# Start-up rework: first weight loads, token preparation and the split schedule of the first projection

A Trainium2 kernel in Tile, reviewed for correctness before it was run.

## The reference

~~~python
import jax, jax.numpy as jnp
from jax import lax
import numpy as np
D_MODEL = 2048
BATCH = 1
SEQ = 256
DEPTH = 1
N_META = 16
POOL_WIDTH = D_MODEL // 2
POOL_WINDOWS = (2, 4, 8, 16)
N_POOL_GROUPS = len(POOL_WINDOWS)
POOL_GROUP_DIM = POOL_WIDTH // N_POOL_GROUPS
CONV_WIDTH = D_MODEL // 2
CONV_KERNEL = 31
D_FF = 4 * D_MODEL
IN_COLS = POOL_WIDTH + 2 * CONV_WIDTH + 2 * D_MODEL
RMS_EPS = 1e-6
LN_EPS = 1e-5
kernel_name = "hybrid_pool_conformer_gated_block"
def rms_norm(x, g):
    xf = x.astype(jnp.float32)
    y = xf * lax.rsqrt(jnp.mean(xf * xf, axis=-1, keepdims=True) + RMS_EPS)
    return (y * g.astype(jnp.float32)).astype(x.dtype)
def layer_norm(x, g, b):
    xf = x.astype(jnp.float32)
    mu = jnp.mean(xf, axis=-1, keepdims=True)
    var = jnp.mean(jnp.square(xf - mu), axis=-1, keepdims=True)
    y = (xf - mu) * lax.rsqrt(var + LN_EPS)
    return (y * g.astype(jnp.float32) + b.astype(jnp.float32)).astype(x.dtype)
def causal_multiscale_pool(z, w_grp, scale):
    B, L, _ = z.shape
    zf = z.astype(jnp.float32).reshape(B, L, N_POOL_GROUPS, POOL_GROUP_DIM)
    cs = jnp.cumsum(zf, axis=1)
    pos = jnp.arange(L)
    means = []
    for g, w in enumerate(POOL_WINDOWS):
        csg = cs[:, :, g]
        lag = jnp.pad(csg[:, : L - w], ((0, 0), (w, 0), (0, 0)))
        cnt = jnp.minimum(pos + 1, w).astype(jnp.float32)[None, :, None]
        means.append((csg - lag) / cnt)
    pooled = jnp.stack(means, axis=2)
    d = (pooled - zf).astype(z.dtype)
    y = jnp.einsum('blgc,gcd->blgd', d, w_grp).reshape(B, L, POOL_WIDTH)
    return y * scale
def conformer_conv(v, gate, w_dw, b_dw, ln_g, ln_b):
    a = v * jax.nn.sigmoid(gate)
    c = lax.conv_general_dilated(
        a, w_dw[:, None, :], window_strides=(1,),
        padding=[(CONV_KERNEL - 1, 0)],
        dimension_numbers=('NWC', 'WIO', 'NWC'),
        feature_group_count=CONV_WIDTH) + b_dw
    return jax.nn.silu(layer_norm(c, ln_g, ln_b))
def setup_inputs(seed: int = 0) -> dict:
    key = jax.random.key(seed)
    ks = jax.random.split(key, 24)
    f32 = jnp.float32
    n = lambda k, shape, s: jax.random.normal(k, shape, f32) * s
    gain = lambda k, shape: 1.0 + 0.05 * jax.random.normal(k, shape, f32)
    return {
        "x": jax.random.normal(ks[0], (BATCH, SEQ, D_MODEL), f32),
        "meta": n(ks[1], (N_META, D_MODEL), 1.0),
        "g_pre_mix": gain(ks[2], (DEPTH, D_MODEL)),
        "w_in": n(ks[3], (DEPTH, D_MODEL, IN_COLS), D_MODEL ** -0.5),
        "w_pool_grp": n(ks[4], (DEPTH, N_POOL_GROUPS, POOL_GROUP_DIM, POOL_GROUP_DIM), POOL_GROUP_DIM ** -0.5),
        "pool_scale": gain(ks[5], (DEPTH, POOL_WIDTH)),
        "w_pool_out": n(ks[6], (DEPTH, POOL_WIDTH, D_MODEL), POOL_WIDTH ** -0.5),
        "w_dw": n(ks[7], (DEPTH, CONV_KERNEL, CONV_WIDTH), CONV_KERNEL ** -0.5),
        "b_dw": n(ks[8], (DEPTH, CONV_WIDTH), 0.02),
        "conv_ln_g": gain(ks[9], (DEPTH, CONV_WIDTH)),
        "conv_ln_b": n(ks[10], (DEPTH, CONV_WIDTH), 0.02),
        "w_conv_out": n(ks[11], (DEPTH, CONV_WIDTH, D_MODEL), CONV_WIDTH ** -0.5),
        "w_o": n(ks[12], (DEPTH, D_MODEL, D_MODEL), D_MODEL ** -0.5),
        "g_post_mix": gain(ks[13], (DEPTH, D_MODEL)),
        "g_pre_mlp": gain(ks[14], (DEPTH, D_MODEL)),
        "w_up": n(ks[15], (DEPTH, D_MODEL, D_FF), D_MODEL ** -0.5),
        "w_down": n(ks[16], (DEPTH, D_FF, D_MODEL), D_FF ** -0.5),
        "g_post_mlp": gain(ks[17], (DEPTH, D_MODEL)),
    }
def reference(x, meta, g_pre_mix, w_in, w_pool_grp, pool_scale, w_pool_out,
              w_dw, b_dw, conv_ln_g, conv_ln_b, w_conv_out, w_o, g_post_mix,
              g_pre_mlp, w_up, w_down, g_post_mlp):
    B = x.shape[0]
    meta_b = jnp.broadcast_to(meta[None].astype(x.dtype), (B, N_META, D_MODEL))
    h = jnp.concatenate([meta_b, x], axis=1)
    splits = np.cumsum([POOL_WIDTH, CONV_WIDTH, CONV_WIDTH, D_MODEL]).tolist()
    for l in range(DEPTH):
        u = rms_norm(h, g_pre_mix[l])
        proj = u @ w_in[l]
        z_pool, v_conv, g_conv, gate_a, gate_b = jnp.split(proj, splits, axis=-1)
        y_a = causal_multiscale_pool(z_pool, w_pool_grp[l], pool_scale[l]) @ w_pool_out[l]
        y_b = conformer_conv(v_conv, g_conv, w_dw[l], b_dw[l],
                             conv_ln_g[l], conv_ln_b[l]) @ w_conv_out[l]
        m = jax.nn.sigmoid(gate_a) * y_a + jax.nn.sigmoid(gate_b) * y_b
        h = h + rms_norm(m @ w_o[l], g_post_mix[l])
        u = rms_norm(h, g_pre_mlp[l])
        f = jnp.square(jax.nn.relu(u @ w_up[l])) @ w_down[l]
        h = h + rms_norm(f, g_post_mlp[l])
    return h[:, N_META:]
_drawn_inputs = setup_inputs
def setup_inputs(seed=0):
    import zlib
    import numpy as np
    out = dict(_drawn_inputs(seed))
    spreads = {}
    factors = {'b_dw': 3.682, 'conv_ln_b': 6.905}
    for name, (base, spread) in spreads.items():
        noise = np.random.default_rng([zlib.crc32(name.encode()), seed]).standard_normal(out[name].shape)
        drawn = base * np.exp(spread * noise) if base else spread * noise
        out[name] = __import__('jax').numpy.asarray(drawn.astype(out[name].dtype))
    for name, factor in factors.items():
        out[name] = (out[name] * factor).astype(out[name].dtype)
    return out
~~~

## The kernel before

This version passed the check below.

Parts that the change does not touch are left out, as marked.

~~~python
from contextlib import ExitStack
import concourse.bass as bass
import concourse.tile as tile
from concourse import mybir
from concourse.masks import make_identity
from concourse._compat import with_exitstack
F32 = mybir.dt.float32
F32R = mybir.dt.float32r
AF = mybir.ActivationFunctionType
ALU = mybir.AluOpType
PSUM = bass.MemoryType.PSUM
P = 128
CK = 4
CW = 512
RMS_EPS = 1e-6
LN_EPS = 1e-5
class Plan:
    HOP = 0.15
    FIXED = ("PE", "SP")
    def __init__(self):
        self.work = []
        self.writer = {}
# ... lines 23 to 40 left out
    def order(self):
# ... lines 42 to 51 left out
        for i in reversed(range(n)):
            _, cost, _, _, late = self.work[i]
            for a in after[i]:
                due[i] = min(due[i], due[a] - cost - late - self.HOP)
        missing = [len(w[3]) for w in self.work]
        free_at = [0.0] * n
        clock = {w[0]: 0.0 for w in self.work}
        queue = {e: [i for i in range(n) if self.work[i][0] == e] for e in clock}
        start = [0.0] * n
        def begin(i):
            return max(clock[self.work[i][0]], free_at[i])
        for _ in range(n):
            best = None
            for e, q in queue.items():
                can = [i for i in (q[:1] if e in self.FIXED else q) if not missing[i]]
                if not can:
                    continue
                first = min(begin(i) for i in can)
                i = min((i for i in can if begin(i) <= first + self.HOP), key=lambda i: (due[i], i))
                if best is None or begin(i) < begin(best):
                    best = i
            e, cost, _, _, late = self.work[best]
            start[best] = begin(best)
            clock[e] = start[best] + cost
            queue[e].remove(best)
            for a in after[best]:
                free_at[a] = max(free_at[a], clock[e] + late + self.HOP)
                missing[a] -= 1
        self.start = start
# ... lines 81 to 85 left out
def hybrid_block(ctx: ExitStack, tc: tile.TileContext, ins: dict, out: bass.AP):
# ... lines 87 to 89 left out
    T, D = x.shape
    M = meta.shape[0]
    L = M + T
    NT = T // P
    KD = D // P
    w_in = ins["w_in"][0]
    w_grp = ins["w_pool_grp"][0]
    NG, GD, _ = w_grp.shape
# ... lines 98 to 103 left out
    TAPS, CC = w_dw.shape
    PW = NG * GD
    KP = PW // P
    KC = CC // P
    FF = w_up.shape[1]
    PAD = TAPS - 1 - M
    assert PAD >= 0 and KP == KC == 8
    const = ctx.enter_context(tc.tile_pool(name="const", bufs=1))
    big = ctx.enter_context(tc.tile_pool(name="big", bufs=1))
    raws = ctx.enter_context(tc.tile_pool(name="raws", bufs=3))
    parts = ctx.enter_context(tc.tile_pool(name="parts", bufs=1))
    tmp = ctx.enter_context(tc.tile_pool(name="tmp", bufs=2))
    psA = ctx.enter_context(tc.tile_pool(name="psA", bufs=6, space=PSUM))
    psB = ctx.enter_context(tc.tile_pool(name="psB", bufs=2, space=PSUM))
    def f32(ap):
        return ap.bitcast(F32)
    def acc_tile(name):
        return psA.tile([P, CW], F32, tag="acc", name=name)
    def misc_tile(name):
        return psB.tile([P, CW], F32, tag="misc", name=name)
# ... lines 124 to 126 left out
    LATER = (0, None)
    FETCH = (0, late)
# ... lines 129 to 132 left out
    def drain(us=None):
        credit["us"] += us or 0.0
        while pending and (us is None or credit["us"] >= pending[0][0]):
# ... lines 136 to 145 left out
            elif f is None and us is not None:
                break
        credit["us"] = min(credit["us"], pending[0][0]) if pending else 0.0
    def columns(w, k0, nk, c0, shape=(CK, CW)):
        ck, cw = shape
        return [(w[(k0 + kc) * P:(k0 + kc + ck) * P, c0:c0 + cw]
                 .rearrange("(k p) c -> p k c", p=P), shape) for kc in range(0, nk, ck)]
    NB = D // CW
    G0 = PW + 2 * CC
    HALF = (2 * CK, CW // 2)
    HALF_CW = CW // 2
# ... lines 157 to 164 left out
        stream += columns(w_in, 0, KD, G0 + n * CW)
    stream.append((w_grp.rearrange("g (k p) c -> p (g k) c", p=P), (NG * GD // P, GD)))
    for w, nk in ((w_pool_out, KP), (w_conv_out, KC)):
        for n in range(NB):
            stream += columns(w, 0, nk, n * CW)
    for n in range(NB):
        stream += columns(w_o, 0, KD, n * CW)
    spare = {len(stream) + 1: "s0", len(stream) + 2: "s1"}
    PF = 2 * CW
    NP = FF // PF
    standing_chunks.update(range(len(stream), len(stream) + NB + 2))
    stream += columns(w_up, 0, KD, 0)
    stream += columns(w_up, 0, KD, CW, HALF)
    FIRST = KD // HALF[0]
    opened = []
    at = {"n": 0}
    LINE = 16
    PLACES = {n: (2, 1) for n in standing_chunks}
    KEYS = [f"{tag}{b}" for tag in ("lo", "hi") for b in range(3)]
    ready = {}
    def part_room(key, name):
        return parts.tile([P, CK * CW + 3 * LINE], F32R, tag=key, name=name)
    for key in KEYS:
        ready[key] = part_room(key, f"{key[:2]}_{key[2]}")
    def part_tile(tag, n):
        key = f"{tag}{n % 3}"
        room = ready.pop(key) if key in ready else part_room(key, f"{tag}_{n}")
        place = PLACES.get(n, (1, 1))[("hi", "lo").index(tag)]
        shift = (place - 1 - 3 * KEYS.index(key)) % 4 * LINE
        return room[:, shift:shift + CK * CW]
    def open_chunk(queues=(nc.sync,) * 4):
        n = at["n"]
        at["n"] += 1
        src, (rows, width) = stream[n]
        raw = raws.tile([P, CK * CW], F32, tag="raw", name=f"raw_{n}")
        if n in spare:
            both = big.tile([P, 2, CK * CW], F32R, tag=spare[n], name=f"parts_{n}")
            hi, lo = both[:, 0, :], both[:, 1, :]
        else:
            hi, lo = part_tile("hi", n), part_tile("lo", n)
        raw, hi, lo = (t.rearrange("p (k c) -> p k c", k=rows) for t in (raw, hi, lo))
        pieces = rows if n < FIRST + 1 else 1
        k = rows // pieces
        loads = 4 if n < FIRST else 1
        for i in range(loads):
            sl = slice(i * rows // loads, (i + 1) * rows // loads)
            queues[i].dma_start(raw[:, sl, :], src[:, sl, :])
        def high(sl):
            nc.scalar.copy(hi[:, sl, :], raw[:, sl, :])
        def low(sl):
            nc.vector.tensor_sub(lo[:, sl, :], raw[:, sl, :], f32(hi[:, sl, :]))
        def piece(i):
            def f():
                sl = slice(i * k, (i + 1) * k)
                high(sl)
                low(sl)
            return f
        todo = [piece(i) for i in range(pieces)]
        if n in spare:
            todo = [lambda: high(slice(0, rows)), lambda: low(slice(0, rows))]
        opened.append((hi, lo, todo))
    def split_pieces(c):
        while opened[c][2]:
            opened[c][2].pop(0)()
    def fetch(ahead=2):
        for c in range(ahead + 1):
            if c == len(opened) and at["n"] < len(stream):
                open_chunk()
            if c < len(opened):
                split_pieces(c)
        flush()
        return opened.pop(0)[:2]
    ident = const.tile([P, P], F32, name="ident")
    make_identity(nc, ident)
    ones = const.tile([P, P], F32, name="ones")
    nc.gpsimd.memset(ones, 1.0)
    warm = const.tile([P, 1], F32, name="warm")
    def warm_up(func):
        nc.scalar.activation(warm, ones[:, 0:1], func)
    const.tile([P, 3 * LINE], F32, name="shift")
    x_in = big.tile([P, NT, D], F32, tag="k8", bufs=2, name="x_in")
    m_in = big.tile([M, D], F32, tag="a", name="m_in")
    xv = x.rearrange("(t p) d -> p t d", p=P)
    XB = D // CW
    cols, n_cols = {}, 0
    for name in ("g_pre_mix", "pool_scale", "b_dw", "conv_ln_g", "conv_ln_b", "g_pre_mlp"):
        cols[name] = n_cols
        n_cols += ins[name].shape[1] // P
    vecs = const.tile([P, n_cols], F32, name="vecs")
    def load_rows(queue, *names):
        rows = tmp.tile([48, P], F32, tag="g", name=f"rows_{names[0]}")
        n = 0
        for name in names:
            v = ins[name][0].rearrange("(k p) -> k p", p=P)
            queue.dma_start(rows[n:n + v.shape[0], :], v)
            n += v.shape[0]
        return rows, n, names[0]
    def rows_to_columns(rows, n, name):
        pv = misc_tile(f"pv_{name}")
        nc.tensor.transpose(pv[:, :n], rows[:n, :], ident[:n, :n])
        nc.vector.tensor_copy(vecs[:, cols[name]:cols[name] + n], pv[:, :n])
    def col(name, k):
        return vecs[:, cols[name] + k:cols[name] + k + 1]
    def load_x(queue, b, ts=slice(0, NT)):
        sl = slice(b * CW, (b + 1) * CW)
        queue.dma_start(x_in[:, ts, sl], xv[:, ts, sl])
    nc.sync.dma_start(m_in, meta)
    pre_rows = load_rows(nc.scalar, "g_pre_mix")
    for t, queue in enumerate((nc.sync, nc.scalar)):
        load_x(queue, 0, slice(t, t + 1))
    open_chunk((nc.scalar, nc.sync, nc.sync, nc.sync))
    load_x(nc.scalar, 1)
    load_x(nc.sync, 2)
    open_chunk()
    load_x(nc.sync, 3)
    other_rows = load_rows(nc.gpsimd, "pool_scale", "b_dw", "conv_ln_g", "conv_ln_b", "g_pre_mlp")
    taps_in = big.tile([TAPS, CC], F32, tag="c", name="taps_in")
    nc.gpsimd.dma_start(taps_in, w_dw)
    ssq = const.tile([P, NT + 1, XB], F32, name="ssq")
    nc.gpsimd.memset(ssq, 1.0)
    warm_up(AF.Sqrt)
    idle = misc_tile("idle")
    def keep_warm(n):
        for _ in range(n):
            nc.tensor.transpose(idle[:, :P], ident, ident)
    keep_warm(14)
    rows_to_columns(*pre_rows)
    u = big.tile([P, KD, 2, -(-L // (4 * LINE)) * 4 * LINE], F32R, tag="um", name="u")[:, :, :, :L]
    def meta_tokens():
        pt = misc_tile("xm")[:, :KD * M].rearrange("p (k m) -> p k m", k=KD)
        for k in range(KD):
            nc.tensor.transpose(pt[:, k, :], m_in[:, k * P:(k + 1) * P], ident[:M, :M])
        mg = tmp.tile([P, KD, M], F32, tag="v", bufs=5, name="mg")
        g = vecs[:, cols["g_pre_mix"]:cols["g_pre_mix"] + KD]
        nc.vector.tensor_mul(mg, pt, g[:, :, None].broadcast_to([P, KD, M]))
        nc.scalar.copy(u[:, :, 0, :M], mg)
        nc.vector.tensor_sub(u[:, :, 1, :M], mg, f32(u[:, :, 0, :M]))
    meta_tokens()
    keep_warm(2)
    def x_tile(k):
        pt = acc_tile(f"xt_{k}")[:, :T]
        sl = slice(k * P, (k + 1) * P)
        for t in range(NT):
            nc.tensor.transpose(pt[:, t * P:(t + 1) * P], x_in[:, t, sl], ident)
        nc.scalar.activation(u[:, k, 0, M:], pt, AF.Copy, scale=col("g_pre_mix", k))
        nc.vector.scalar_tensor_tensor(
            u[:, k, 1, M:], pt, col("g_pre_mix", k), f32(u[:, k, 0, M:]),
            op0=ALU.mult, op1=ALU.subtract)
    def sq_tile(b, t):
        sl = slice(b * CW, (b + 1) * CW)
        junk = tmp.tile([P, CW], F32, tag="junk", bufs=1, name=f"sqx_{b}_{t}")
        src, n = (x_in[:, t, sl], P) if t < NT else (m_in[:, sl], M)
        nc.scalar.activation(junk[:n, :], src, AF.Square, accum_out=ssq[:n, t, b:b + 1])
    def rsqrt(r, q, var):
        nc.vector.reciprocal(r, q)
        nc.vector.tensor_mul(q, r, r)
        nc.vector.tensor_mul(q, q, var)
        nc.vector.tensor_scalar(q, q, -0.5, 1.5, op0=ALU.mult, op1=ALU.add)
        nc.vector.tensor_mul(r, r, q)
    rb = const.tile([P, L], F32, name="rb")
    sc = {}
    def scale_roots():
        tot = tmp.tile([P, NT + 1], F32, tag="tot", name="tot0")
        nc.vector.reduce_sum(tot, ssq, axis=mybir.AxisListType.X)
        nc.vector.tensor_scalar(tot, tot, 1.0 / D, RMS_EPS, op0=ALU.mult, op1=ALU.add)
        sc["r"] = r = const.tile([P, NT + 1], F32, name="r_in")
        q = tmp.tile([P, NT + 1], F32, tag="rs", bufs=1, name="rs_q_in")
        nc.scalar.activation(q, tot, AF.Sqrt)
        warm_up(AF.Sigmoid)
        rsqrt(r, q, tot)
        sc["diag"] = []
        for t in range(NT + 1):
            n = P if t < NT else M
            dg = tmp.tile([P, P], F32, tag="v", bufs=5, name=f"diag_{t}")
            nc.vector.tensor_scalar_mul(dg[:n, :n], ident[:n, :n], r[:n, t:t + 1])
            sc["diag"].append(dg)
    def scale_rows():
# ... lines 342 to 345 left out
        nc.vector.tensor_copy(rb, pb[:, :L])
    def mm3(acc, hi, lo, act, k, cs, first, last):
        off = act.shape[3] - acc.shape[1]
        for n, (w, a) in enumerate(((hi, 0), (hi, 1), (lo, 0))):
            nc.tensor.matmul(acc, w[:, k[0], cs], act[:, k[1], a, off:],
                             start=first and n == 0, stop=last and n == 2)
    def mm2_high(acc, hi, act, k, cs, start, ts=slice(0, T), stop=False):
        off = act.shape[3] - T
        nc.tensor.matmul(acc.rearrange("p (a t) -> p a t", a=2)[:, :, ts], hi[:, k[0], cs],
                         act[:, k[1], :, off + ts.start:off + ts.stop], start=start, stop=stop,
                         skip_group_check=True)
    def mm2_low(acc, lo, act, k, cs, stop=False):
        off = act.shape[3] - T
        nc.tensor.matmul(acc[:, :T], lo[:, k[0], cs], act[:, k[1], 0, off:],
                         start=False, stop=stop, skip_group_check=True)
    def mm2(acc, hi, lo, act, k, cs, first, last):
        mm2_high(acc, hi, act, k, cs, first, stop=last)
        mm2_low(acc, lo, act, k, cs, stop=last)
    def acc_tiles(name, n=CW // P):
        return [acc_tile(f"acc_{name}_{j}") for j in range(n)]
    def project(act, nk, evac, name, mm=mm2, width=CW, shape=HALF, fill=0.0):
        ck, cw = shape
        accs = [acc[:, :width] for acc in acc_tiles(name, cw // P)]
        for kc in range(nk // ck):
            hi, lo = fetch()
            for j, acc in enumerate(accs):
                for k in range(ck):
                    kk = kc * ck + k
                    mm(acc, hi, lo, act, (k, kk), slice(j * P, (j + 1) * P), kk == 0, kk == nk - 1)
                if kc == nk // ck - 1:
                    flush(1)
# ... lines 377 to 379 left out
    def halves(acc, name):
        t = tmp.tile([P, T], F32, tag="v", bufs=5, name=f"half_{name}")
        nc.scalar.copy(t, acc[:, :T])
        s = tmp.tile([P, T], F32, tag="v", bufs=5, name=f"sum_{name}")
        nc.vector.tensor_add(s, t, acc[:, T:])
        return s
    def split(dst, k, src):
        def f():
            nc.scalar.copy(dst[:, k, 0, :], src)
            nc.vector.tensor_sub(dst[:, k, 1, :], src, f32(dst[:, k, 0, :]))
        late.append(f)
    taps = const.tile([P, KC, TAPS], F32, name="taps")
    conv = {}
    gv = []
    def conv_tile(q):
        def first():
            nc.scalar.activation(conv["c"][:, q, :], conv["a"][:, q, 0:T], AF.Identity,
                                 scale=taps[:, q, 0:1], bias=col("b_dw", q))
        def tap(i):
# ... lines 399 to 402 left out
            return f
        return [(0, first)] + [(0.39, tap(i)) for i in range(1, TAPS)]
    def evac_v(j, acc):
        v = tmp.tile([P, L], F32, tag="v", bufs=5, name=f"v_{j}")
        nc.vector.tensor_mul(v, acc[:, :L], rb)
        gv.append(v)
    def evac_g(j0):
        def f(j, acc):
            q = j0 + j
            g = tmp.tile([P, L], F32, tag="g", name=f"g_{q}")
            nc.vector.tensor_mul(g, acc[:, :L], rb)
            def gated():
                nc.scalar.activation(g, g, AF.Sigmoid)
                nc.vector.tensor_mul(conv["a"][:, q, PAD:], gv.pop(0), g)
                pending.extend(conv_tile(q))
            late.append(gated)
        return f
    def pieces_to(n):
        while first["split"] < min(n, (FIRST + 1) * HALF[0]):
            c = first["split"] // HALF[0]
            if c == at["n"]:
                open_chunk()
            opened[c][2].pop(0)()
            first["split"] += 1
    first = {"split": 0}
    accs = [acc[:, :L] for acc in acc_tiles("v0", HALF_CW // P)]
    squares = [(b, t) for b in range(XB) for t in range(NT + 1)]
    LEAD = 4
    for k in range(-LEAD, KD):
        if k < 0:
            x_tile(k + LEAD)
        pieces_to(k + LEAD + 1 + max(k, 0) * 8 // KD)
        if k < 0:
            continue
        if k >= HALF[0] and k % 2:
            sq_tile(*squares.pop(0))
        for j, acc in enumerate(accs):
            mm3(acc, *opened[k // HALF[0]][:2], u, (k % HALF[0], k), slice(j * P, (j + 1) * P),
                k == 0, k == KD - 1)
        if k % 2:
            for kx in range(k + LEAD - 1, min(k + LEAD + 1, KD)):
                x_tile(kx)
    del opened[:FIRST]
    def after_first():
        scale_rows()
        for j, acc in enumerate(accs):
            evac_v(j, acc)
    def tap_columns():
        rows_to_columns(*other_rows)
        pt = misc_tile("taps_t")
        for q in range(KC):
            nc.tensor.transpose(pt[:, q * 32:q * 32 + TAPS], taps_in[:, q * P:(q + 1) * P],
                                ident[:TAPS, :TAPS])
        nc.vector.tensor_copy(
            taps, pt[:, :KC * 32].rearrange("p (q t) -> p q t", t=32)[:, :, :TAPS])
        conv["a"] = big.tile([P, KC, PAD + L], F32, tag="a", name="a")
        nc.gpsimd.memset(conv["a"][:, :, :PAD], 0.0)
        conv["c"] = big.tile([P, KC, T], F32, tag="c", name="c")
    def first_g(j, acc):
        pending.append((0, lambda: evac_g(0)(j, acc)))
    def square_item(s_):
        return (0, lambda: sq_tile(*s_))
# ... lines 465 to 471 left out
    z = big.tile([P, KP, L], F32, tag="s1", name="z")
    GK = GD // P
# ... lines 474 to 479 left out
    d = big.tile([P, KP, 2, T], F32R, tag="k8", bufs=2, name="d")
    sums = big.tile([P, 2 * KP - GK, L], F32, tag="k8", bufs=2, name="sums")
    def level(g):
        return (sums[:, g * GK:KP, :], sums[:, KP + (g - 1) * GK:, :])[g % 2]
    def pool_items(g):
        w = 1 << g
        src = level(g - 1)[:, GK:, :] if g else z
        dst = level(g)
        lo_ = 2 * w - 1
        q0 = g * GK
        box = {}
        def add(q):
            def f():
                nc.vector.tensor_add(dst[:, q:q + GK, lo_:], src[:, q:q + GK, lo_:],
                                     src[:, q:q + GK, lo_ - w:L - w])
            return f
        def diff():
            box["dm"] = dm = tmp.tile([P, GK, T], F32, tag="junk", bufs=1, name=f"dm_{g}")
# ... lines 498 to 507 left out
    ln = {}
    def sum_items(key, dst, src):
        def add4():
            nc.vector.tensor_add(dst()[:, 0:4, :], src()[:, 0:4, :], src()[:, 4:8, :])
        def add2():
            nc.vector.tensor_add(dst()[:, 0:2, :], dst()[:, 0:2, :], dst()[:, 2:4, :])
# ... lines 514 to 518 left out
    def ln_start():
        ln["sq"] = big.tile([P, KC, T], F32, tag="a", name="sq")
    def ln_mean():
        ln["mean"] = mean = tmp.tile([P, T], F32, tag="v", bufs=5, name="mean")
        nc.vector.tensor_scalar_mul(mean, ln["m"][:, :T], 1.0 / CC)
    QW = 4
# ... lines 525 to 532 left out
    def ln_root():
        ln["var"], ln["r"], ln["q"] = (
            tmp.tile([P, T], F32, tag="v", bufs=5, name=f"ln_{n}") for n in ("var", "r", "q"))
# ... lines 536 to 547 left out
    def block_t(acc, hi, lo, act, kc, nk, t, ks=range(CK)):
        ts_ = slice(t * P, (t + 1) * P)
        for k in ks:
            kk = kc * CK + k
# ... lines 552 to 578 left out
    def block(n):
        return slice(n * CW, (n + 1) * CW)
    def u_of(k):
        return u[:, k, :, M:]
# ... lines 583 to 587 left out
    for b in range(2):
        sg[b] = big.tile([P, NT, D], F32, tag=f"s{b}", name=f"sg{b}")
        for n in range(NB):
            project_t(u_of, KD, evac_gate(b, n), f"gate{b}{n}", fill=2.5)
    y = big.tile([P, KP, 2, T], F32R, tag="k8", bufs=2, name="y")
    hi, lo = fetch()
    for g in range(NG):
        for j in range(GK):
            q = g * GK + j
            acc = (acc_tile if q < KP - 2 else misc_tile)(f"acc_grp_{q}")[:, :T]
            for k in range(GK):
                mm3(acc, hi, lo, d, (g * GK + k, g * GK + k), slice(j * P, (j + 1) * P),
                    k == 0, k == GK - 1)
            nc.scalar.activation(y[:, q, 0, :], acc, AF.Copy, scale=col("pool_scale", q))
# ... lines 602 to 604 left out
    def ln_out():
        ln["out"] = big.tile([P, KC, 2, T], F32R, tag="k8", bufs=2, name="s_act")
# ... lines 607 to 639 left out
    m = big.tile([P, LINE + KD * 2 * T], F32R, tag="um", name="m")[:, LINE:].rearrange(
# ... lines 641 to 659 left out
    mts = big.tile([P, CC // CW * 2, CW], F32, tag="c", name="mts")
# ... lines 661 to 666 left out
    h1 = big.tile([P, NT, D], F32, tag="k8", bufs=2, name="h1")
    nc.gpsimd.dma_start(h1, xv)
    g_mix = big.tile([P, D], F32, tag="a", name="g_mix")
    nc.gpsimd.dma_start(g_mix, ins["g_post_mix"].broadcast_to([P, D]))
    og = big.tile([P, NT, D], F32, tag="k8", bufs=2, name="og")
    class Norm:
        def __init__(self, name):
            self.ssq = const.tile([P, NT, NB], F32, name=f"ssq_{name}")
            self.v, self.q, self.r = (const.tile([P, NT, 1], F32, name=f"{n}_{name}")
# ... lines 676 to 680 left out
        def steps(self, t, last=None):
            v, q, r = self.v[:, t], self.q[:, t], self.r[:, t]
            def root():
                nc.vector.scalar_tensor_tensor(v, self.ssq[:, t, NB - 1:] if last is None else last,
                                               1.0 / D, v, op0=ALU.mult, op1=ALU.add)
                nc.scalar.activation(q, v, AF.Sqrt)
# ... lines 687 to 698 left out
    def square_of(src, norm, t, n, scale=1.0):
        junk = tmp.tile([P, CW], F32, tag="junk", bufs=1, name=f"sq_{norm}_{n}_{t}")
        nc.scalar.activation(junk, src, AF.Square, scale=scale, accum_out=norm[:, t, n:n + 1])
    def last_factor(dst, acc, n):
        nc.vector.tensor_mul(dst, acc, g_mix[:, block(n)])
# ... lines 704 to 719 left out
    def u2_tiles(t0, n, k0, nk):
        pt = misc_tile(f"ht_{t0}_{k0}").rearrange("p (k c) -> p k c", k=nk)
        for i in range(nk):
            for t in range(n):
                nc.tensor.transpose(pt[:, i, t * P:(t + 1) * P],
                                    h1[:, t0 + t, (k0 + i) * P:(k0 + i + 1) * P], ident)
        sl = slice(t0 * P, (t0 + n) * P)
        def high():
            for i in range(nk):
                nc.scalar.activation(u2[:, k0 + i, 0, sl], pt[:, i, :], AF.Copy,
                                     scale=col("g_pre_mlp", k0 + i))
        def low(i):
            nc.vector.scalar_tensor_tensor(
                u2[:, k0 + i, 1, sl], pt[:, i, :], col("g_pre_mlp", k0 + i),
                f32(u2[:, k0 + i, 0, sl]), op0=ALU.mult, op1=ALU.subtract)
        return high, low
    assert NT == 2 and NB == 4 and CK == 4
    last_o = acc_tiles("o_last", NT)
    two = project_t_but_two(m_of, KD, last_o)
    while len(opened) < 3:
        open_chunk()
    split_pieces(1)
    split_pieces(0)
# ... lines 743 to 775 left out
    def up_high(kc, t):
        for k in range(CK):
            for j, acc in enumerate(accs):
                kk = kc * CK + k
                mm2_high(acc, ups[kc][0], u2, (k, kk), slice(j * P, (j + 1) * P),
                         t == 0 and kk == 0, slice(t * P, (t + 1) * P))
    def up_low(kc):
        for k in range(CK):
            for j, acc in enumerate(accs):
                mm2_low(acc, ups[kc][1], u2, (k, kc * CK + k), slice(j * P, (j + 1) * P))
    up_high(0, 0)
    both(u2_tiles(0, 1, 2 * CK, CK))
# ... lines 788 to 802 left out
    up_low(1)
    open_chunk()
    split_pieces(0)
    for k0 in (3 * CK, 3 * CK + 2):
# ... lines 807 to 816 left out
    KH = PF // (2 * P)
    forms = []
    for b in range(2):
        room = big.tile([P, b * LINE + KD * T], F32R, tag=f"s{b}", name=f"forms_{b}")
        forms.append(room[:, b * LINE:].rearrange("p (f k a t) -> p f k a t", f=4, k=KH, a=2))
    F_raw = big.tile([P, 2 * NT * D // 2], F32, tag="k8", bufs=2, name="F_raw")
    F = F_raw[:, :NT * D // 2].rearrange("p (t n c) -> p t n c", t=NT, n=2)
    Q = F_raw[:, NT * D // 2:].rearrange("p (f k t) -> p f k t", f=4, k=KH)
# ... lines 825 to 827 left out
    for b, tag in enumerate("ac"):
        room_of[b] = big.tile([P, CK * CW], F32, tag=tag, name=f"raw_{tag}")
    for b in range(3):
        room_of[2 + b] = raws.tile([P, CK * CW], F32, tag="raw", name=f"raw_m{b}")
# ... lines 832 to 838 left out
    FIRST_PIECE = "U1a0 U1a1 U1b0 R U1b1 P1 X1 X3"
    PIECE = "U1a0 U1a1 P1 X1 U1b0 U1b1 X3"
    NEXT = "U0a0+ P5 X2 P6 X4 P7 U0a1+ P3 U0b0+ P2 U0b1+ P4"
    LAST_PIECE = "U1a0 U1a1 Y1 U1b0 U1b1 X1 Y3 Y2 Y4 X2 X3 X4"
    steps = []
    for i in range(NP):
        text = (FIRST_PIECE + " " + NEXT if i == 0 else
                PIECE + " " + NEXT if i < NP - 1 else LAST_PIECE)
        steps += [(s[:-1], i + 1) if s[-1] == "+" else (s, i) for s in text.split()]
    products = [s for s in steps if s[0] != "R"]
    RAW_OF = {"P1": "B11", "P5": "B11", "P6": "B11", "P4": "B11", "P3": "B22", "P7": "B12",
              "P2": "B21"}
    SUM_FOR = {"P5": ("B11", "B12"), "P6": ("B11", "B22"), "P7": ("B12", "B22"),
               "P4": ("B11", "B21")}
    AT = {"B11": (0, 0), "B12": (0, 1), "B21": (1, 0), "B22": (1, 1),
# ... lines 854 to 878 left out
    def load(r):
        src, (rows, width) = source(*r)
        room = room_at[r] = free_rooms.pop(0)
        plan.add("SP", 3.2, lambda: nc.sync.dma_start(
            room_of[room].rearrange("p (k c) -> p k c", k=rows), src),
            writes=(f"raw{room}",), late=2.0)
    def loads():
        while to_load and free_rooms:
            load(to_load.pop(0))
# ... lines 888 to 891 left out
    def weights(m_):
        while uses and uses[0][0] <= m_:
            done = len(last_use_order) - len(uses)
            _, what, raws_ = uses.pop(0)
            rooms = [room_at[r] for r in raws_]
            names = [f"raw{r}" for r in rooms]
            if what == "sum":
                a_, b_ = (room_of[r][:, :CK * CW] for r in rooms)
                plan.add("DVE", 2.29, lambda: nc.vector.tensor_add(a_, a_, b_),
                         reads=names, writes=names[:1])
            else:
                box = split_at[m_] = {}
                raw = room_of[rooms[0]][:, :CK * CW]
                n, q = first_n + m_, (first_n + m_) % 3
                if products[m_][0][0] == "U":
                    PLACES[n] = (2, 1)
                rows, width = HALF if products[m_][0][0] == "U" else (CK, CW)
                def high():
                    box["flat"] = part_tile("hi", n)
                    nc.scalar.copy(box["flat"], raw)
                    box["hi"] = box["flat"].rearrange("p (k c) -> p k c", k=rows)
                def low():
                    lo = part_tile("lo", n)
                    nc.vector.tensor_sub(lo, raw, f32(box["flat"]))
                    box["lo"] = lo.rearrange("p (k c) -> p k c", k=rows)
                plan.add("ACT", 1.91, high, reads=names, writes=(f"hi{q}",))
                plan.add("DVE", 2.29, low, reads=names + [f"hi{q}"], writes=(f"lo{q}",))
            for r in raws_:
                if last_use[r] == done:
                    free_rooms.append(room_at[r])
            loads()
    last_use_order = list(uses)
    ssq2 = const.tile([P, NT, NB], F32, name="ssq2")
    r2 = const.tile([P, NT], F32, name="r2")
# ... lines 926 to 928 left out
    def mean2():
        box2["v"] = v = tmp.tile([P, NT], F32, tag="tot", name="tot2")
        nc.vector.reduce_sum(v, ssq2, axis=mybir.AxisListType.X)
        nc.vector.tensor_scalar(v, v, 1.0 / D, RMS_EPS, op0=ALU.mult, op1=ALU.add)
    def root2():
        box2["q"] = tmp.tile([P, NT], F32, tag="rs", bufs=1, name="rs_q_2")
        nc.scalar.activation(box2["q"], box2["v"], AF.Sqrt)
    def diag2():
        rsqrt(r2, box2["q"], box2["v"])
        box2["diag"] = []
        for t in range(NT):
            dg = tmp.tile([P, P], F32, tag="g", name=f"diag2_{t}")
# ... lines 941 to 946 left out
    def up_pair(h, pr, i, accs, acc_names, s_name, s_tile):
        box = {}
        def half(j):
            def f():
                box[j] = tmp.tile([P, T], F32, tag="v", bufs=5, name=f"half_{h}{pr}{j}_{i}")
# ... lines 952 to 963 left out
        if "rb" in plan.writer:
            relu_squared(*rest)
        else:
            unscaled.append(rest)
    unscaled = []
    def relu_squared(h, pr, i, s_name, box):
        ks = slice(2 * pr, 2 * pr + 2)
        G = forms[h]
        def relu():
            s = box["s"]
            nc.vector.scalar_tensor_tensor(s, s, 0.0, rb[:, None, :T].broadcast_to([P, 2, T]),
                                           op0=ALU.max, op1=ALU.mult)
        plan.add("DVE", 0.75, relu, reads=(s_name, "rb"), writes=(s_name,))
        def square():
# ... lines 978 to 982 left out
        A = f"A{h}{pr}"
# ... lines 984 to 997 left out
        def dst(part):
            return G[:, A1:A2 + 1, ks, part, :]
        def src():
            return box["s"].rearrange("p j (f t) -> p f j t", f=2)
        plan.add("ACT", 0.68, lambda: nc.scalar.copy(dst(0), src()), reads=(s_name,), writes=(A,))
        plan.add("DVE", 0.70, lambda: nc.vector.tensor_sub(dst(1), src(), f32(dst(0))),
                 reads=(s_name, A), writes=(A + "l",))
        if i == NP - 1:
# ... lines 1006 to 1012 left out
    def split_form(b, f, name, q, q_name):
        G = forms[b]
        src = [f"{q_name}{pr}" for pr in range(2)]
        plan.add("ACT", 0.68, lambda: nc.scalar.copy(G[:, f, :, 0, :], Q[:, q]),
                 reads=src, writes=(name,))
        plan.add("DVE", 0.70, lambda: nc.vector.tensor_sub(
            G[:, f, :, 1, :], Q[:, q], f32(G[:, f, :, 0, :])),
            reads=src + [name], writes=(name + "l",))
    def up_done(h, pr, i, accs, acc_names):
        if i == 0:
            n = 2 * h + pr
            up_pair(h, pr, i, accs, acc_names, f"F{n}", lambda: F[:, n // 2, n % 2, :])
        else:
            up_pair(h, pr, i, accs, acc_names, "s",
                    lambda: Q[:, SQ].rearrange("p k t -> p (k t)"))
    def act_names(h, f):
# ... lines 1029 to 1031 left out
        return [name, name + "l"]
    def down(acc, box, h, f, start, stop, cs=slice(0, CW)):
        for k in range(KH):
            for n, (a_, w_) in enumerate(((0, "hi"), (0, "lo"), (1, "hi"))):
# ... lines 1036 to 1038 left out
    FORM = {"P1": (0, A1), "P2": (1, A1), "P3": (1, S4), "P4": (1, A2), "P5": (0, S1),
            "P6": (1, S2), "P7": (0, S3)}
    BANK = {"P1": "a", "P6": "a", "P7": "a", "P4": "a", "P5": "b", "P3": "b", "P2": "b"}
    OPENS = ("P1", "P5", "P2")
    GIVES = {"P1": (0, 0, 1, True), "P2": (0, 0, 1, False), "P3": (0, 1, 1, False),
             "P4": (1, 0, 1, True), "P5": (1, 1, 1, True), "P6": (0, 1, -1, True),
             "P7": (1, 1, -1, False)}
    def give(s, i):
        t, n, sign, first_ = GIVES[s]
        bank, dst, name = banks[BANK[s]], F[:, t, n, :], f"F{2 * t + n}"
        def f():
            if i == 0 and first_:
                nc.vector.tensor_scalar_mul(dst, bank, float(sign))
            else:
                (nc.vector.tensor_add if sign > 0 else nc.vector.tensor_sub)(dst, dst, bank)
        plan.add("DVE", 0.69, f, reads=(BANK[s], name), writes=(name,))
    def half_names(m_):
        q = (first_n + m_) % 3
        return [f"hi{q}", f"lo{q}"]
    def product_up(m_, s, i):
        h, pr, c = int(s[1]), "ab".index(s[2]), int(s[3])
        pair = [banks["u0"], banks["u1"]]
        for j in range(2):
            def f(j=j):
                for k in range(HALF[0]):
                    kk = c * HALF[0] + k
                    mm2(pair[j], split_at[m_]["hi"], split_at[m_]["lo"], u2, (k, kk),
                        slice(j * P, (j + 1) * P), kk == 0, kk == KD - 1)
            plan.add("PE", 2.72, f, reads=half_names(m_), writes=(f"u{j}",))
        if c == 1:
# ... lines 1069 to 1077 left out
    LAST_BANK = {(0, 0): "a", (0, 1): "b", (1, 0): "u0", (1, 1): "u1"}
    def product_last(m_, s, i):
        h, n = AT[s]
        for t, f in ((0, A1), (1, A2)):
            name = LAST_BANK[n, t]
            plan.add("PE", 2.72, lambda t=t, f=f, name=name: down(
                banks[name], split_at[m_], h, f, h == 0, h == 1),
                reads=half_names(m_) + act_names(h, f), writes=(name,))
        for t in range(NT if h == 1 else 0):
            name, blk = LAST_BANK[n, t], f"F{2 * t + n}"
            plan.add("DVE", 0.69, lambda t=t, name=name: nc.vector.tensor_add(
# ... lines 1089 to 1094 left out
    def last_of_first(j):
        def f():
            for k in range(CK):
                kk = 3 * CK + k
                cs = slice(j * P, (j + 1) * P)
                if kk < KD - 1:
                    mm2(accs[j], hi, lo, u2, (k, kk), cs, False, False)
                else:
                    mm2_low(accs[j], lo, u2, (k, kk), cs)
                    mm2_high(accs[j], hi, u2, (k, kk), cs, False, stop=True)
        return f
    q0 = (first_n - 1) % 3
    for j in range(4):
        plan.add("PE", 1.36, last_of_first(j), reads=(f"hi{q0}", f"lo{q0}"),
                 writes=(f"x{j // 2}{j % 2}",))
    loads()
    for t in range(NT):
        for n in range(NB):
# ... lines 1113 to 1120 left out
    for s, i in steps:
        if s == "R":
# ... lines 1123 to 1127 left out
            continue
        for w in range(m_, min(m_ + 3, len(products))):
            weights(w)
        if m_ >= tail:
# ... lines 1132 to 1136 left out
    Fx = room_of[room_f][:, :CK * CW].rearrange("p (t n c) -> p t n c", t=NT, n=2)
    plan.add("SP", 3.2, lambda: nc.sync.dma_start(g_mlp, ins["g_post_mlp"].broadcast_to([P, D])),
             writes=(f"raw{room_g}",), late=2.0)
    def tokens_of(t, n):
# ... lines 1141 to 1165 left out
    def finish_down(t, cuts):
        for n, (c0, c1) in enumerate(zip(cuts, cuts[1:])):
            dst = dst_of(t, c0, c1)
            def f(dst=dst, c0=c0, c1=c1, queue=(nc.sync, nc.scalar)[n % 2]):
                nc.vector.scalar_tensor_tensor(dst, dst, norm3.r[:, t], h1[:, t, c0:c1],
                                               op0=ALU.mult, op1=ALU.add)
# ... lines 1172 to 1190 left out
    last_ssq = const.tile([P, 2], F32, name="last_ssq")
    for e, cs in enumerate(col_halves):
# ... lines 1193 to 1197 left out
        def half_done(e=e, cs=cs):
            s_ = tmp.tile([P, HALF_CW], F32, tag="v", bufs=5, name=f"last_{e}")
            nc.vector.tensor_add(s_, Fx[:, 1, 1, cs], banks["ab"[e]][:, cs])
            junk = tmp.tile([P, CW], F32, tag="junk", bufs=1, name=f"sq_last_{e}")
# ... lines 1202 to 1215 left out
_INS = ["x", "meta", "g_pre_mix", "w_in", "w_pool_grp", "pool_scale", "w_pool_out", "w_dw",
        "b_dw", "conv_ln_g", "conv_ln_b", "w_conv_out", "w_o", "g_post_mix", "g_pre_mlp",
        "w_up", "w_down", "g_post_mlp"]
def kernel(**inputs):
# ... lines 1220 to 1224 left out
    for name in _INS:
        a = _np.ascontiguousarray(inputs[name])
        arrays[f"in_{name}_dram"] = a
        args[name] = nc.dram_tensor(f"in_{name}_dram", a.shape, mybir.dt.from_np(a.dtype),
                                    kind="ExternalInput").ap()
    out = nc.dram_tensor("out_0_dram", inputs["x"].shape, F32, kind="ExternalOutput").ap()
# ... lines 1231 to 1235 left out
~~~

## The change

The change shortens the start of the kernel. The first weight chunk is fetched in uneven pieces, with a single row group on the ACT queue first, so the first split and matmul can begin sooner. The meta-token transposes no longer wait behind the gain-vector transpose, and fewer dummy transposes run ahead of them. The third chunk's split pieces move to the last four steps of the first projection, two per step, so they do not compete with the pieces that the running matmuls need.

~~~diff
--- before.py
+++ after.py
@@ -191,9 +191,9 @@
         room = ready.pop(key) if key in ready else part_room(key, f"{tag}_{n}")
         place = PLACES.get(n, (1, 1))[("hi", "lo").index(tag)]
         shift = (place - 1 - 3 * KEYS.index(key)) % 4 * LINE
         return room[:, shift:shift + CK * CW]
-    def open_chunk(queues=(nc.sync,) * 4):
+    def open_chunk(first=((2, nc.sync),) * 4):
         n = at["n"]
         at["n"] += 1
         src, (rows, width) = stream[n]
         raw = raws.tile([P, CK * CW], F32, tag="raw", name=f"raw_{n}")
@@ -204,12 +204,13 @@
             hi, lo = part_tile("hi", n), part_tile("lo", n)
         raw, hi, lo = (t.rearrange("p (k c) -> p k c", k=rows) for t in (raw, hi, lo))
         pieces = rows if n < FIRST + 1 else 1
         k = rows // pieces
-        loads = 4 if n < FIRST else 1
-        for i in range(loads):
-            sl = slice(i * rows // loads, (i + 1) * rows // loads)
-            queues[i].dma_start(raw[:, sl, :], src[:, sl, :])
+        i = 0
+        for n_, queue in first if n < FIRST else ((rows, nc.sync),):
+            sl = slice(i, i + n_)
+            queue.dma_start(raw[:, sl, :], src[:, sl, :])
+            i += n_
         def high(sl):
             nc.scalar.copy(hi[:, sl, :], raw[:, sl, :])
         def low(sl):
             nc.vector.tensor_sub(lo[:, sl, :], raw[:, sl, :], f32(hi[:, sl, :]))
@@ -271,9 +272,9 @@
     nc.sync.dma_start(m_in, meta)
     pre_rows = load_rows(nc.scalar, "g_pre_mix")
     for t, queue in enumerate((nc.sync, nc.scalar)):
         load_x(queue, 0, slice(t, t + 1))
-    open_chunk((nc.scalar, nc.sync, nc.sync, nc.sync))
+    open_chunk(((1, nc.scalar), (1, nc.sync), (2, nc.sync), (2, nc.sync), (2, nc.sync)))
     load_x(nc.scalar, 1)
     load_x(nc.sync, 2)
     open_chunk()
     load_x(nc.sync, 3)
@@ -286,22 +287,22 @@
     idle = misc_tile("idle")
     def keep_warm(n):
         for _ in range(n):
             nc.tensor.transpose(idle[:, :P], ident, ident)
-    keep_warm(14)
-    rows_to_columns(*pre_rows)
+    keep_warm(8)
     u = big.tile([P, KD, 2, -(-L // (4 * LINE)) * 4 * LINE], F32R, tag="um", name="u")[:, :, :, :L]
     def meta_tokens():
         pt = misc_tile("xm")[:, :KD * M].rearrange("p (k m) -> p k m", k=KD)
         for k in range(KD):
             nc.tensor.transpose(pt[:, k, :], m_in[:, k * P:(k + 1) * P], ident[:M, :M])
+        rows_to_columns(*pre_rows)
         mg = tmp.tile([P, KD, M], F32, tag="v", bufs=5, name="mg")
         g = vecs[:, cols["g_pre_mix"]:cols["g_pre_mix"] + KD]
         nc.vector.tensor_mul(mg, pt, g[:, :, None].broadcast_to([P, KD, M]))
         nc.scalar.copy(u[:, :, 0, :M], mg)
         nc.vector.tensor_sub(u[:, :, 1, :M], mg, f32(u[:, :, 0, :M]))
     meta_tokens()
-    keep_warm(2)
+    keep_warm(4)
     def x_tile(k):
         pt = acc_tile(f"xt_{k}")[:, :T]
         sl = slice(k * P, (k + 1) * P)
         for t in range(NT):
@@ -430,9 +431,9 @@
     LEAD = 4
     for k in range(-LEAD, KD):
         if k < 0:
             x_tile(k + LEAD)
-        pieces_to(k + LEAD + 1 + max(k, 0) * 8 // KD)
+        pieces_to(min(k + LEAD + 1, KD) + 2 * max(k - KD + LEAD + 1, 0))
         if k < 0:
             continue
         if k >= HALF[0] and k % 2:
             sq_tile(*squares.pop(0))
~~~

## The check

The check is the build for the chip, then a run in the instruction-level simulator with its race detector on. The run must end, and the outputs must be finite and agree with the reference within bounds. The ways it can end:

A. it passes
B. a data race: two accesses to the same memory (SBUF, PSUM or DRAM) that nothing orders, a PSUM bank conflict among them
C. a semaphore race: a wait that different increments can meet, or an increment or clear that is not ordered with a wait and can change what the wait sees
D. deadlock or hang: instructions wait on each other for ever, whether the build finds the cycle, the simulator stops, or the run times out
E. NaN or inf turns up in an output or on the way
F. wrong values: finite, but they differ from the reference by more than the check allows
G. a read of memory that was never written or still holds another tile's data, or an access out of bounds
H. the build refuses the kernel: no space, an operand or instruction that the hardware rules do not allow, or a check of the builder such as low-precision accumulation
I. the chip stops the program with an error

## The review, before the run

**PSUM slots of tag "misc" (least trust).** `psB` has `bufs=2`, and three tiles now overlap.

- `idle` is first written by `keep_warm(8)` and is accessed again by `keep_warm(4)` after `meta_tokens()`.
- `xm` is written by the 16 meta transposes. It stays live until `tensor_mul(mg, pt, ...)`, which needs `vecs`.
- `pv_g_pre_mix` is now first written while both others are live. The copy into `vecs` depends on it.

Before the change, `pv` came second and was released by its `tensor_copy`, so `xm` could take that slot. Now `xm` cannot be freed before `pv` has run, so `pv` must take the slot of `idle`. That slot is freed only after the last `keep_warm(4)` transpose.

On a strict program-order PE stream this would be a cycle: the `pv` transpose waits for four transposes behind it. Tile, however, reorders ready work. The four transposes read only `ident` and write `idle`, which already has a slot. They need neither `pv` nor `vecs`, and they are not first writes of a tile, so the per-tag order does not hold them back.

The scheduler can issue them before the `pv` transpose, release `idle`, and give its bank to `pv`. The first-write order `idle`, `xm`, `pv` is kept. The omitted lines could contain another `keep_warm`, but it would also be ready from the start.

When `pv` takes over the bank, the earlier writers are PE transposes and nobody reads `idle`. Tile orders the later DVE read of `pv` after its transpose. No unordered access or bank conflict appears.

**Gain vector.** `rows_to_columns(*pre_rows)` still precedes `tensor_mul(mg, ...)` and every `x_tile`, which uses `col("g_pre_mix", k)`. Every reader of these columns therefore follows the writer in the trace.

**Chunk loads.** `FIRST = KD // HALF[0] = 16 // 8 = 2`, and those chunks have 8 row groups. The explicit list sums 1+1+2+2+2 = 8, and the default sums 4×2 = 8. Later chunks take `((rows, nc.sync),)`, the same single load as before. `sl = slice(i, i + n_)` with `i += n_` covers the rows without gap or overlap.

The conditional expression in the `for` header selects the whole iterable. `piece(i)` has its own parameter, and `k = rows // pieces` is not rebound by the load loop. Each `high(sl)` reads one row group that lies inside one DMA, so Tile orders it. A `[128, 1, 256]` transfer is legal. No caller with the old `queues` argument is visible.

**Split schedule.** The new target is `min(k + 5, 16) + 2 * max(k - 11, 0)`.

- For k = -4 to 11 it runs from 1 to 16.
- For k = 12, 13, 14, 15 it is 18, 20, 22, 24.

The matmul at step k needs piece k split, which means at least k+1 pieces, and this always holds. The final count is 24 = `(FIRST + 1) * HALF[0]`, so chunk 2 is fully split when `del opened[:FIRST]` runs. The next `fetch()` then finds its `todo` empty, as before.

Chunk 2 is opened when `split` reaches 16, where `c == at["n"] == 2`. This now happens at k = 12 instead of k = 8. It is the third `raw` tile of a `bufs=3` pool, and its `hi2`/`lo2` rooms are fresh, so nothing can block there.

**Other buffers.** `x_tile` calls, the two `v0` accumulators in `psA`, `squares` and the `x_in` loads are unchanged in count and relative order. `mg` is still the first "v" tile. `rows_g_pre_mix` holds one of the two "g" slots slightly longer, but no third "g" tile is needed before it is freed.

**Semaphores and numerics.** There are no hand-written semaphores in the changed code. Products, accumulation order and rounding are the same. Dummy transposes write a bank that is never read as `idle`.

The remaining doubt is whether the scheduler really moves `keep_warm(4)` past the blocked `pv` transpose. If it does not, the build reports a slot deadlock.

Chances: A 0.75, B 0.02, C 0.01, D 0.16, E 0.01, F 0.02, G 0.01, H 0.02, I 0.00.

Forecast: A.

## The result

The version deadlocked.

~~~text
DeadlockException: Deadlock detected!
Tile pv_g_pre_mix_153 (needed by I-154, InstMatmult from kernel.py::265) is waiting for a slot of tag 'misc' of pool 'psB' (bufs=2); all of that tag's slots are held by idle_126, xm_136.
Tile a_662 (needed by I-663, InstMemset from kernel.py::460) is waiting for a slot of tag 'a' (without tag= or offset=, a tile's tag is its name) of pool 'big' (bufs=1); all of that tag's slots are held by m_in_94.
Tile raw_3_404 (needed by I-407, InstDMACopy from kernel.py::211) is waiting for a slot of tag 'raw' of pool 'raws' (bufs=3); all of that tag's slots are held by raw_0_101, raw_1_109, raw_2_356.
If the tiles on a line above must be live at the same time, raise bufs= for their tag or give some of them another tag.
  line 1232, in kernel: with tile.TileContext(nc) as tc:
~~~

## The repair

A later version passed the same check. Against the failing version:

~~~diff
--- before.py
+++ after.py
@@ -285,19 +285,19 @@
     nc.gpsimd.memset(ssq, 1.0)
     warm_up(AF.Sqrt)
     idle = misc_tile("idle")
     def keep_warm(n):
         for _ in range(n):
             nc.tensor.transpose(idle[:, :P], ident, ident)
     keep_warm(8)
     u = big.tile([P, KD, 2, -(-L // (4 * LINE)) * 4 * LINE], F32R, tag="um", name="u")[:, :, :, :L]
     def meta_tokens():
-        pt = misc_tile("xm")[:, :KD * M].rearrange("p (k m) -> p k m", k=KD)
+        pt = acc_tile("xm")[:, :KD * M].rearrange("p (k m) -> p k m", k=KD)
         for k in range(KD):
             nc.tensor.transpose(pt[:, k, :], m_in[:, k * P:(k + 1) * P], ident[:M, :M])
         rows_to_columns(*pre_rows)
         mg = tmp.tile([P, KD, M], F32, tag="v", bufs=5, name="mg")
         g = vecs[:, cols["g_pre_mix"]:cols["g_pre_mix"] + KD]
         nc.vector.tensor_mul(mg, pt, g[:, :, None].broadcast_to([P, KD, M]))
         nc.scalar.copy(u[:, :, 0, :M], mg)
         nc.vector.tensor_sub(u[:, :, 1, :M], mg, f32(u[:, :, 0, :M]))
     meta_tokens()
~~~

## Why

**The tiles in code order.** `psB` has `bufs=2`, and three tiles of tag "misc" meet at the start of the failing version.

1. `idle` is first written by `keep_warm(8)`.
2. `xm` is written by the 16 transposes of `m_in` in `meta_tokens()`.
3. `pv_g_pre_mix` is first written by the transpose inside `rows_to_columns(*pre_rows)`. This is the waiter.
4. `nc.vector.tensor_copy(vecs[...], pv[:, :n])` reads `pv`.
5. `nc.vector.tensor_mul(mg, pt, ...)` reads `xm` and the gain columns of `vecs`. It is the last use of `xm`.
6. `keep_warm(4)` writes `idle` again.

A slot comes back only after every access to its tile. The last use of each holder stands after the waiter.

**Who waits for whom.** At step 3 both slots are taken. `xm` is freed only by step 5, which needs `vecs` from step 4, which needs the transpose of step 3. Since `xm` is first written before `pv`, that leg is a cycle, and no reordering of other work can open it.

The only other slot is that of `idle`. It stays held at least until the four transposes of step 6, which follow the waiter on the same engine. The build had not freed it when it stopped, hence the first line of the message: "all of that tag's slots are held by idle_126, xm_136."

**Why the earlier version passed.** There the order was `idle`, `pv`, `xm`. `pv` was used up by its `tensor_copy`, so `xm` could take its slot while `idle` stayed live. Moving `rows_to_columns(*pre_rows)` behind the meta transposes kept `xm` live across `pv` and raised the demand from two slots to three.

**The other two message lines.** They fit as consequences. `a` waits for `m_in`, whose squares come after `meta_tokens()`: of the four, the loop of the first projection reaches one, (0, 2), at k = 13. `raw_3` waits for `raw_0` to `raw_2`, whose splits come after `meta_tokens()`. The passing version leaves all of those lines alone.

**The repair.** One line changes: `xm` now comes from `acc_tile`, tag "acc" of `psA` with `bufs=6`. Tag "misc" then has only `idle` and `pv` live here, which fit two slots even if `idle` is held through `keep_warm(4)`.

In `psA` the next first writes are `xt_0` to `xt_3` and the two `v0` accumulators, seven tiles with `xm` for six slots. `xm` is freed by the `tensor_mul`, which waits for nothing in `psA`, so no new cycle arises. This is a cure: the third live tile is gone from the pool.

**What has nothing to do with it.** The uneven loads in `open_chunk`, the new `pieces_to` schedule and the counts 8 and 4 are the same in the passing version.

**What stays open.** Nothing printed shows why the scheduler had not freed `idle` by issuing the four transposes ahead of the blocked one. They look ready, since they read only `ident` and already have their bank. Splits of `raw_0` also need neither `pv` nor `vecs`, yet `raw_0` was still held. That suggests ready work was not freely moved past blocked work on the same engine (the load of `raw_2`, on another queue, did get its slot), but this is an inference. Left-out lines could also use `idle` later. Restoring the old place of `rows_to_columns`, or dropping `keep_warm(4)`, are other candidates, not run.

## On a chip

The build stops, so no program reaches a chip, and nothing shown ran there. If the same order were emitted with waits for the banks, the tensor queue would hang: the Trainium skill, "TensorE: Matmul & The Clock Gate", says matmuls start and end in program order, and the `pv` transpose would stand before the four transposes it waits for. A wait of `pv` for the bank of `xm` would hang wherever the four transposes stood, since by the code the last reader of `xm` needs the result of `pv`.

## The review in hindsight

The review found the cause and chose another letter. It counted three "misc" tiles on two slots, saw that `xm` cannot be freed before `pv`, named the transposes behind `pv`, called this the least trusted place and gave D 0.16.

The step that went wrong is "The scheduler can issue them before the `pv` transpose, release `idle`, and give its bank to `pv`." That the scheduler may reorder ready work was weighed as likely to happen here, though the review's last paragraph named the doubt. No line of the kernel forces it: no dependency puts `keep_warm(4)` ahead of `rows_to_columns(*pre_rows)`, and the code places it after.

The check before any run was one the review had made itself. At the first write of `pv`, the last printed use of each holder, the `tensor_mul` for `xm` and `keep_warm(4)` for `idle`, lies further down in the code. With both slots in that state the kernel had no slot it could count on. The review's other checks, on loads, split counts and the `raw` pool, stand: those lines are unchanged in the version that passed.

## What to carry to other kernels

When a change moves a tile's first write between another tile's write and its read, count the live tiles of that tag at that point against `bufs`. For each holder find its last use in code order: if all of them come after the waiter, and each needs the waiter or is kept behind it in its engine's order, treat it as a deadlock, even where its data would let one be moved ahead. A scratch tile used again later, such as a warm-up target, holds its slot over the whole span between its uses. In a deadlock report, look for the line whose wait closes the cycle; other lines may only be stuck behind it.
